# Moving the gate-times-up products of the seven-product up phases from GpSimd to the Vector engine, with the loop bounds of both engines redrawn

A Trainium2 kernel in raw Bass, reviewed for correctness before it was run.

## The reference

~~~python
import math
import jax, jax.numpy as jnp
from jax import lax
import numpy as np
D_MODEL = 1024
BATCH = 1
SEQ = 512
DEPTH = 2
N_A_LAYERS = DEPTH // 2
N_B_LAYERS = DEPTH - N_A_LAYERS
HEAD_DIM = 128
GDN_HEADS = 6
GDN_WIDTH = GDN_HEADS * HEAD_DIM
CONV_WIDTH = 4
CHUNK = 64
FOX_HEADS = 6
FOX_WIDTH = FOX_HEADS * HEAD_DIM
Q_BLOCK = 128
MEM_LEN = 256
MEM_HEADS = 4
MEM_HEAD_DIM = 64
MEM_WIDTH = MEM_HEADS * MEM_HEAD_DIM
MIX_WIDTH = GDN_WIDTH + MEM_WIDTH
A_IN_WIDTH = 4 * GDN_WIDTH + 2 * GDN_HEADS + MEM_WIDTH
B_IN_WIDTH = FOX_WIDTH + MEM_WIDTH
KV_WIDTH = 2 * FOX_WIDTH + FOX_HEADS
FFN_HIDDEN = 2816
EPS = 1e-6
NEG_INF = -1e30
kernel_name = "yoco_gdn_fox_macaron_memory"
def rmsnorm(x, gain):
    x32 = x.astype(jnp.float32)
    y = x32 * lax.rsqrt(jnp.mean(x32 * x32, axis=-1, keepdims=True) + EPS)
    return (y * gain.astype(jnp.float32)).astype(x.dtype)
def l2norm(x):
    x32 = x.astype(jnp.float32)
    return x32 * lax.rsqrt(jnp.sum(x32 * x32, axis=-1, keepdims=True) + EPS)
def swiglu(x, w_gate_up, w_down):
    gate, up = jnp.split(x @ w_gate_up, 2, axis=-1)
    return (jax.nn.silu(gate) * up) @ w_down
def causal_depthwise_conv(x, w):
    c = x.shape[-1]
    return lax.conv_general_dilated(
        x, w[:, None, :].astype(x.dtype), window_strides=(1,),
        padding=((CONV_WIDTH - 1, 0),), dimension_numbers=("NWC", "WIO", "NWC"),
        feature_group_count=c)
def chunk_gated_delta_rule(q, k, v, g, beta):
    bsz, s, h, dk = q.shape
    dv = v.shape[-1]
    n = s // CHUNK
    def chunks(t):
        return t.reshape(bsz, n, CHUNK, h, -1).transpose(0, 3, 1, 2, 4)
    q, k, v = chunks(q), chunks(k), chunks(v)
    g = g.reshape(bsz, n, CHUNK, h).transpose(0, 3, 1, 2)
    beta = beta.reshape(bsz, n, CHUNK, h).transpose(0, 3, 1, 2)
    g = jnp.cumsum(g, axis=-1)
    causal = jnp.tril(jnp.ones((CHUNK, CHUNK), dtype=bool))
    strict = jnp.tril(jnp.ones((CHUNK, CHUNK), dtype=bool), k=-1)
    gdiff = g[..., :, None] - g[..., None, :]
    decay = jnp.where(causal, jnp.exp(jnp.where(causal, gdiff, 0.0)), 0.0)
    k_beta = k * beta[..., None]
    lower = jnp.where(strict, jnp.einsum("bhnid,bhnjd->bhnij", k_beta, k) * decay, 0.0)
    system = lower + jnp.eye(CHUNK, dtype=jnp.float32)
    rhs = jnp.concatenate([v * beta[..., None], k_beta * jnp.exp(g)[..., None]], axis=-1)
    sol = lax.linalg.triangular_solve(system, rhs, left_side=True, lower=True,
                                      unit_diagonal=True)
    u_vals, w_keys = sol[..., :dv], sol[..., dv:]
    qk = jnp.where(causal, jnp.einsum("bhnid,bhnjd->bhnij", q, k) * decay, 0.0)
    g_last = g[..., -1]
    k_tail = k * jnp.exp(g_last[..., None] - g)[..., None]
    q_head = q * jnp.exp(g)[..., None]
    xs = tuple(jnp.moveaxis(t, 2, 0) for t in (q_head, qk, u_vals, w_keys, k_tail, g_last))
    def step(state, inp):
        q_c, qk_c, u_c, w_c, kt_c, gl_c = inp
        v_new = u_c - jnp.einsum("bhck,bhkv->bhcv", w_c, state)
        out = (jnp.einsum("bhck,bhkv->bhcv", q_c, state)
               + jnp.einsum("bhij,bhjv->bhiv", qk_c, v_new))
        state = (state * jnp.exp(gl_c)[..., None, None]
                 + jnp.einsum("bhck,bhcv->bhkv", kt_c, v_new))
        return state, out
    state0 = jnp.zeros((bsz, h, dk, dv), jnp.float32)
    _, out = lax.scan(step, state0, xs)
    return out.transpose(1, 0, 3, 2, 4).reshape(bsz, s, h, dv)
def gdn_mixer(u, w_in, conv_w, A_log, dt_bias, out_norm):
    bsz, s, _ = u.shape
    proj = u @ w_in
    o0 = 3 * GDN_WIDTH
    o1 = 4 * GDN_WIDTH
    qkv = proj[..., :o0]
    z = proj[..., o0:o1]
    a = proj[..., o1:o1 + GDN_HEADS]
    b = proj[..., o1 + GDN_HEADS:o1 + 2 * GDN_HEADS]
    q_mem = proj[..., o1 + 2 * GDN_HEADS:]
    qkv = jax.nn.silu(causal_depthwise_conv(qkv, conv_w))
    qkv = qkv.reshape(bsz, s, 3, GDN_HEADS, HEAD_DIM)
    q = l2norm(qkv[:, :, 0]) * (HEAD_DIM ** -0.5)
    k = l2norm(qkv[:, :, 1])
    v = qkv[:, :, 2].astype(jnp.float32)
    beta = jax.nn.sigmoid(b.astype(jnp.float32))
    g = -jnp.exp(A_log.astype(jnp.float32)) * jax.nn.softplus(
        a.astype(jnp.float32) + dt_bias.astype(jnp.float32))
    o = chunk_gated_delta_rule(q, k, v, g, beta)
    z = z.reshape(bsz, s, GDN_HEADS, HEAD_DIM).astype(jnp.float32)
    o = rmsnorm(o, out_norm) * jax.nn.silu(z)
    return o.reshape(bsz, s, GDN_WIDTH).astype(u.dtype), q_mem
def shared_fox_kv(h, kv_norm, kv_w, kv_b_f):
    bsz, s, _ = h.shape
    p = rmsnorm(h, kv_norm) @ kv_w
    k = p[..., :FOX_WIDTH].reshape(bsz, s, FOX_HEADS, HEAD_DIM)
    v = p[..., FOX_WIDTH:2 * FOX_WIDTH].reshape(bsz, s, FOX_HEADS, HEAD_DIM)
    log_f = jax.nn.log_sigmoid(p[..., 2 * FOX_WIDTH:].astype(jnp.float32)
                               + kv_b_f.astype(jnp.float32))
    c = jnp.cumsum(log_f, axis=1).transpose(0, 2, 1)
    return k, v, c
def forgetting_attention(q, k, v, c):
    bsz, s, h, d = q.shape
    nb = s // Q_BLOCK
    scale = d ** -0.5
    q_blocks = q.reshape(bsz, nb, Q_BLOCK, h, d).transpose(1, 0, 3, 2, 4)
    c_blocks = c.reshape(bsz, h, nb, Q_BLOCK).transpose(2, 0, 1, 3)
    key_pos = jnp.arange(s)
    def attend(args):
        q_i, c_i, i = args
        logits = jnp.einsum("bhqd,bshd->bhqs", q_i, k).astype(jnp.float32) * scale
        logits = logits + c_i[..., None] - c[:, :, None, :]
        q_pos = i * Q_BLOCK + jnp.arange(Q_BLOCK)
        causal = key_pos[None, :] <= q_pos[:, None]
        p = jax.nn.softmax(jnp.where(causal, logits, NEG_INF), axis=-1)
        return jnp.einsum("bhqs,bshd->bqhd", p.astype(v.dtype), v)
    out = lax.map(attend, (q_blocks, c_blocks, jnp.arange(nb)))
    return out.transpose(1, 0, 2, 3, 4).reshape(bsz, s, h * d).astype(q.dtype)
def memory_attention(q, mem_n, w_kv):
    bsz, s, _ = q.shape
    m = mem_n.shape[1]
    kv = mem_n @ w_kv
    k = kv[..., :MEM_WIDTH].reshape(bsz, m, MEM_HEADS, MEM_HEAD_DIM)
    v = kv[..., MEM_WIDTH:].reshape(bsz, m, MEM_HEADS, MEM_HEAD_DIM)
    q = q.reshape(bsz, s, MEM_HEADS, MEM_HEAD_DIM)
    logits = jnp.einsum("bqhd,bmhd->bhqm", q, k).astype(jnp.float32) * (MEM_HEAD_DIM ** -0.5)
    p = jax.nn.softmax(logits, axis=-1)
    out = jnp.einsum("bhqm,bmhd->bqhd", p.astype(v.dtype), v)
    return out.reshape(bsz, s, MEM_WIDTH)
def setup_inputs(seed: int = 0) -> dict:
    key = jax.random.key(seed)
    ks = iter(jax.random.split(key, 32))
    def nrm(shape, scale):
        return scale * jax.random.normal(next(ks), shape, jnp.float32)
    def gain(shape):
        return 1.0 + nrm(shape, 0.02)
    x = nrm((BATCH, SEQ, D_MODEL), 1.0)
    mem = nrm((BATCH, MEM_LEN, D_MODEL), 1.0)
    ffn1_norm = gain((DEPTH, D_MODEL))
    ffn1_w_gate_up = nrm((DEPTH, D_MODEL, 2 * FFN_HIDDEN), D_MODEL ** -0.5)
    ffn1_w_down = nrm((DEPTH, FFN_HIDDEN, D_MODEL), FFN_HIDDEN ** -0.5)
    mix_norm = gain((DEPTH, D_MODEL))
    ffn2_norm = gain((DEPTH, D_MODEL))
    ffn2_w_gate_up = nrm((DEPTH, D_MODEL, 2 * FFN_HIDDEN), D_MODEL ** -0.5)
    ffn2_w_down = nrm((DEPTH, FFN_HIDDEN, D_MODEL), FFN_HIDDEN ** -0.5)
    gdn_w_in = nrm((N_A_LAYERS, D_MODEL, A_IN_WIDTH), D_MODEL ** -0.5)
    gdn_conv = nrm((N_A_LAYERS, CONV_WIDTH, 3 * GDN_WIDTH), CONV_WIDTH ** -0.5)
    gdn_A_log = jnp.log(jax.random.uniform(next(ks), (N_A_LAYERS, GDN_HEADS),
                                           jnp.float32, 1.0, 16.0))
    dt = jnp.exp(jax.random.uniform(next(ks), (N_A_LAYERS, GDN_HEADS), jnp.float32,
                                    math.log(1e-3), math.log(1e-1)))
    gdn_dt_bias = dt + jnp.log(-jnp.expm1(-dt))
    gdn_out_norm = gain((N_A_LAYERS, HEAD_DIM))
    fox_w_in = nrm((N_B_LAYERS, D_MODEL, B_IN_WIDTH), D_MODEL ** -0.5)
    w_out = nrm((DEPTH, MIX_WIDTH, D_MODEL), MIX_WIDTH ** -0.5)
    mem_norm = gain((D_MODEL,))
    mem_w_kv = nrm((DEPTH, D_MODEL, 2 * MEM_WIDTH), D_MODEL ** -0.5)
    kv_norm = gain((D_MODEL,))
    kv_w = nrm((D_MODEL, KV_WIDTH), D_MODEL ** -0.5)
    kv_b_f = 2.0 + nrm((FOX_HEADS,), 0.1)
    final_norm = gain((D_MODEL,))
    return {"x": x, "mem": mem,
            "ffn1_norm": ffn1_norm, "ffn1_w_gate_up": ffn1_w_gate_up, "ffn1_w_down": ffn1_w_down,
            "mix_norm": mix_norm,
            "ffn2_norm": ffn2_norm, "ffn2_w_gate_up": ffn2_w_gate_up, "ffn2_w_down": ffn2_w_down,
            "gdn_w_in": gdn_w_in, "gdn_conv": gdn_conv, "gdn_A_log": gdn_A_log,
            "gdn_dt_bias": gdn_dt_bias, "gdn_out_norm": gdn_out_norm,
            "fox_w_in": fox_w_in, "w_out": w_out,
            "mem_norm": mem_norm, "mem_w_kv": mem_w_kv,
            "kv_norm": kv_norm, "kv_w": kv_w, "kv_b_f": kv_b_f,
            "final_norm": final_norm}
def reference(x, mem, ffn1_norm, ffn1_w_gate_up, ffn1_w_down, mix_norm,
              ffn2_norm, ffn2_w_gate_up, ffn2_w_down,
              gdn_w_in, gdn_conv, gdn_A_log, gdn_dt_bias, gdn_out_norm,
              fox_w_in, w_out, mem_norm, mem_w_kv, kv_norm, kv_w, kv_b_f, final_norm):
    bsz, s, _ = x.shape
    mem_n = rmsnorm(mem, mem_norm)
    h = x
    shared_k = shared_v = shared_c = None
    for l in range(DEPTH):
        h = h + 0.5 * swiglu(rmsnorm(h, ffn1_norm[l]), ffn1_w_gate_up[l], ffn1_w_down[l])
        u = rmsnorm(h, mix_norm[l])
        if l < N_A_LAYERS:
            main, q_mem = gdn_mixer(u, gdn_w_in[l], gdn_conv[l], gdn_A_log[l],
                                    gdn_dt_bias[l], gdn_out_norm[l])
        else:
            proj = u @ fox_w_in[l - N_A_LAYERS]
            q_fox = proj[..., :FOX_WIDTH].reshape(bsz, s, FOX_HEADS, HEAD_DIM)
            q_mem = proj[..., FOX_WIDTH:]
            main = forgetting_attention(q_fox, shared_k, shared_v, shared_c)
        mem_out = memory_attention(q_mem, mem_n, mem_w_kv[l])
        h = h + jnp.concatenate([main, mem_out], axis=-1) @ w_out[l]
        h = h + 0.5 * swiglu(rmsnorm(h, ffn2_norm[l]), ffn2_w_gate_up[l], ffn2_w_down[l])
        if l == N_A_LAYERS - 1:
            shared_k, shared_v, shared_c = shared_fox_kv(h, kv_norm, kv_w, kv_b_f)
    return rmsnorm(h, final_norm)
_drawn_inputs = setup_inputs
def setup_inputs(seed=0):
    import zlib
    import numpy as np
    out = dict(_drawn_inputs(seed))
    spreads = {}
    factors = {'ffn1_norm': 4.309,
     'mix_norm': 3.13,
     'ffn2_norm': 5.444,
     'gdn_out_norm': 5.521,
     'mem_norm': 8.0,
     'kv_norm': 7.985,
     'kv_b_f': 7.737,
     'final_norm': 2.75}
    for name, (base, spread) in spreads.items():
        noise = np.random.default_rng([zlib.crc32(name.encode()), seed]).standard_normal(out[name].shape)
        drawn = base * np.exp(spread * noise) if base else spread * noise
        out[name] = __import__('jax').numpy.asarray(drawn.astype(out[name].dtype))
    for name, factor in factors.items():
        out[name] = (out[name] * factor).astype(out[name].dtype)
    return out
~~~

## The kernel before

This version passed the check below.

Parts that the change does not touch are left out, as marked.

~~~python
import math
from contextlib import ExitStack
import concourse.bass as bass
from concourse import mybir
F32 = mybir.dt.float32
F32R = mybir.dt.float32r
ALU = mybir.AluOpType
ACT = mybir.ActivationFunctionType
AX_X = mybir.AxisListType.X
P = 128
D_MODEL = 1024
SEQ = 512
DEPTH = 2
HEAD = 128
HEADS = 6
WIDTH = HEADS * HEAD
CONV = 4
CHUNK = 64
MEM_LEN = 256
MEM_HEADS = 4
MEM_HEAD = 64
MEM_WIDTH = MEM_HEADS * MEM_HEAD
FFN = 2816
EPS = 1e-6
NEG_INF = -1e30
KT = D_MODEL // P
TT = SEQ // P
MT = MEM_LEN // P
NP = FFN // P
HALF = NP // 2
FULL_UNIT = KT * 2 * P
DOWN_UNIT = HALF * P
ROW_B = 32
G_FFN1, G_MIX, G_FFN2, G_KV, G_FINAL, G_MEM = 0, 2 * KT, 4 * KT, 6 * KT, 7 * KT, 8 * KT
G_OUT = 9 * KT
FIRST_GAINS = 2 * KT
GAINS = 9 * KT + 1
MEM_TOKENS_AFTER = (1, 2, 3, 4)
MEM_SUM_AFTER = 5
MEM_AFTER = (6, 7, 8, 9)
MEM_VALUES_AFTER = 10
HEAD_UNITS = 12
BLOCK = 32
BLOCKS = P // BLOCK
HEAD_PAIRS = HEADS // 2
CHUNKS = SEQ // CHUNK
SOLVES = HEAD_PAIRS * CHUNKS
SETS = ((0, 1), (2,))
GDN_MIX = MT + CHUNKS
K_UNITS, Q_UNITS, V_UNITS, QM_UNIT, Z_UNITS = (1, 2, 3), (4, 5, 6), (7, 8, 9), 10, (11, 12, 13)
FOX_STEPS = HEADS * TT
FRONT_PARTS = 4
FIRST_PARTS = 4
Z_TILES = len(Z_UNITS)
X_COLS = (0, 1, 2, 4, 6, 8)
X_LOADS = len(X_COLS) - 1
LAST_DOWN = "down3"
LAST_TILES = (range(0, 2), *(range(a, a + 4) for a in range(2, NP, 4)))
LAST_UNITS = len(LAST_TILES)
HALF_COLS = D_MODEL // 2
FILL_BEFORE, FILL_BETWEEN = 5, 4
FOX_START = {1: (12, 0), 2: (0, 4), 3: (2, 20)}
VALUES_BESIDE = (2, 4, 6, 8, 10, 12)
COLUMNS_BESIDE = 5
MEM_SCORES_BESIDE = 12
SEVEN = ("up1", "up2", "up3")
TOK = SEQ // 2
PAIRS = KT // 2
BLOCK_W = PAIRS * P
DIRECT_W = 3 * BLOCK_W
T4, T2, T3 = 0, 1, 2
S1, S2, S4, S3 = 0, 1, 2, 3
DONE = 5
T4_TILES, T2_TILES, T3_TILES, SUM_TILES, TAKEN_TILES = 2, 6, 10, 14, 18
FREE_TILES = 5
# ... lines 76 to 107 left out
def build_trunk(nc, mem, x, ffn1_norm, ffn1_gu, ffn1_down, mix_norm, ffn2_norm, ffn2_gu, ffn2_down,
# ... lines 109 to 126 left out
    with ExitStack() as ctx:
        def sem(name):
            return ctx.enter_context(nc.semaphore(name))
        base = (nc.sbuf_base + 63) // 64 * 64
        space = nc.sbuf_usable_end - base - 64
        ctx.enter_context(nc.sbuf_tensor("arena", [P, space // 4], F32))
# ... lines 133 to 168 left out
        PAIR_BYTES = 8224
# ... lines 170 to 191 left out
        TILE_B = SEQ * 4
# ... lines 193 to 260 left out
        g_spill = nc.dram_tensor("g_spill", (2, HEADS, SEQ), F32, kind="Internal").ap()
        low_spill = nc.dram_tensor("low_spill", (BLOCKS, SOLVES, BLOCK, BLOCK), F32, kind="Internal").ap()
        tri_spill, tri_t_spill = (nc.dram_tensor(n, (BLOCKS, SOLVES, BLOCK, BLOCK), F32, kind="Internal").ap()
                                  for n in ("tri_spill", "tri_t_spill"))
        FOX_DEEP = 6
# ... lines 266 to 287 left out
        c_spill = nc.dram_tensor("c_spill", (HEADS, SEQ), F32, kind="Internal").ap()
# ... lines 289 to 302 left out
        ps = ctx.enter_context(nc.psum_tensor("ps", [P, 8, SEQ], F32))
        CONSTS = 2
        MIXER_CONSTS = 3
        releases = {"kv0": 0}
        N_REL = KT - 1
        def tile_at(idx, n):
            if idx == 0 or n < T4_TILES:
                return n
# ... lines 311 to 423 left out
        def whole_first(name):
            return fed_by[name] in second_half
        def pair_step(feeder, kk, step):
            done = 0
            for name in SEVEN:
# ... lines 429 to 586 left out
        def _(pe):
# ... lines 588 to 701 left out
            def seven_first(name, u, g):
# ... lines 703 to 705 left out
                last_pair = PAIRS - 1
                def part(product, weights, operand, kk, first=False, last=False):
                    return seven_part(to[product], weights, operands(operand), kk, first=first, last=last)
                pe.wait_ge(direct_lo, NP * x + 1)
# ... lines 710 to 758 left out
            def down_tile(idx, u0, g0, hid_wait=None, i=0):
                for half in range(2):
# ... lines 761 to 764 left out
                    for c in range(HALF):
                        n = half * HALF + c
                        if hid_wait is not None:
                            pe.wait_ge(hid_ready, hid_wait + n + 1)
                        last = split_products(ps[:, bank_of(g0), :], w_hi[s][:, c * P:(c + 1) * P],
# ... lines 770 to 1374 left out
        def _(act):
# ... lines 1376 to 1396 left out
            def square(name, b, c, src, tokens=SEQ, looped=False):
                if not looped:
                    square_free(name, c)
                nc.scalar.activation(gate_up[:, b, 0, 0:tokens], src, ACT.Square).then_inc(sq_ready, 1)
            def bank_of(g0):
                return 2 * (g0 % 2)
# ... lines 1403 to 1446 left out
            def seven_lead_more(name, u, columns):
                x = seven_index(name)
                act.wait_ge(dve_sum, 2 * NP * x + 2)
                columns()
                sum_round(slot(u + 1), S2, S3, BLOCK_W).then_inc(sums_hi, 1)
# ... lines 1452 to 1460 left out
            for name in phases:
# ... lines 1462 to 1523 left out
                elif name == "up0":
                    def step(n, j, nu, i=0):
                        round_hi(u + nu + 2, i)
                        act.wait_ge(evac, g + nu + 1 + 2 * i)
                        nc.scalar.activation(gate_up[:, j, 0, :], gate_up[:, j, 0, :],
                                             ACT.Silu).then_inc(silu_ready, 1)
                        act.wait_ge(prod_ready, n + 1 + 2 * i)
                        at = n + 2 * i
                        nc.scalar.activation(hid_hi[:, bass.ds(at, 1), :], gate_up[:, j, 0:1, :],
# ... lines 1533 to 1559 left out
                elif kind == "up":
                    x = seven_index(name)
                    done = DONE * NP * x
                    def take_first(n, j, i=0, closed=1):
                        act.wait_ge(product_done, done + DONE * n + closed + 2 * DONE * i)
                        nc.scalar.activation(first_taken[:, j, :], ps[:, bank_of(g + n), 0:TOK],
                                             ACT.Copy).then_inc(part_taken, 2 if n == 1 and normed else 1)
                    def silu(n, j, i=0):
                        steps = 3 if n == 0 and normed else 0
                        act.wait_ge(gate_step, 4 * (NP * x + n + 1) + steps + 8 * i)
                        nc.scalar.activation(gate_up[:, j, 0, :], gate_up[:, j, 0, :],
                                             ACT.Silu).then_inc(silu_ready, 1)
                    def take_whole():
                        act.wait_ge(unit_done, u + 1)
# ... lines 1574 to 1576 left out
                    def last_sums(n, i=0):
                        act.wait_ge(pool_sum, 2 * (NP * x + n) + 2 + 4 * i)
                        act.wait_ge(dve_sum, 2 * (NP * x + n) + 2 + 4 * i)
                        act.wait_ge(unit_done, u + n + 2 * i)
                        sum_round(slot(u + 1), S4, S3 + 1, 2 * BLOCK_W).then_inc(hi_ready, 1)
                    def first_sums(n, product, i=0):
                        act.wait_ge(pool_sum, 2 * (NP * x + n) + 1 + 4 * i)
                        act.wait_ge(dve_sum, 2 * (NP * x + n) + 1 + 4 * i)
                        if n == 1 and normed:
                            sum_round(slot(u + 1), S1, S4, 0).then_inc(sums_hi, 3)
                        else:
                            act.wait_ge(product_done, product + 2 * DONE * i)
                            sum_round(slot(u + 1), S1, S4, 0).then_inc(sums_hi, 1)
                    def split_hi(n):
                        k = tile_at(idx, n)
                        act.wait_ge(prod_ready, NP * idx + n + 1)
                        if k == T4_TILES:
                            act.wait_ge(product_done, done + DONE * (NP - 1) + 2)
# ... lines 1595 to 1600 left out
                        if k == TAKEN_TILES:
                            act.wait_ge(evac, g + NP)
                        nc.scalar.activation(hid_hi[:, k, :], hid[:, k, :], ACT.Copy).then_inc(hid_hi_ready, 1)
                    def next_direct(n, i=0):
                        act.wait_ge(raw_in[slot(u + n + 1)], weights_landed(u + n + 1, i))
                        if n == 0:
                            act.wait_ge(product_done, done + 1)
                            direct_round(u, 1, slice(0, PAIRS - 1)).then_inc(direct_hi, 2 if normed else 1)
                            act.wait_ge(product_done, done + 2)
                            direct_round(u, 1, slice(PAIRS - 1, PAIRS)).then_inc(direct_hi, 1)
                        else:
                            act.wait_ge(product_done, done + DONE * n + 2 + 2 * DONE * i)
                            direct_round(u, n + 1, i=i).then_inc(direct_hi, 1)
                    def step(n, j, i=0, split=None):
                        at = done + DONE * n
                        if n:
# ... lines 1617 to 1697 left out
                elif kind == "down":
                    def step(m, j, i=0):
                        round_hi_4(u + 2 * m + 2, i)
                        if m < KT - 1:
# ... lines 1702 to 1987 left out
        def _(dve):
# ... lines 1989 to 2080 left out
            def second_sum(name, u, m, i=0, by=1):
                blocks, at = direct_blocks(slot(u + m)), 2 * (NP * seven_index(name) + m)
                dve.wait_ge(pool_sum, at + 1 + 4 * i)
                nc.vector.tensor_tensor(by_pair(sums[:, S2, :]), by_pair(sums[:, S1, :]), blocks[:, :, 1, :],
                                        ALU.subtract).then_inc(dve_sum, by)
                dve.wait_ge(dve_sum, at + 1 + 4 * i)
                nc.vector.tensor_tensor(by_pair(sums[:, S4, :]), blocks[:, :, 3, :], by_pair(sums[:, S2, :]),
                                        ALU.subtract).then_inc(dve_sum, 1)
            def direct_cut(u, m, pairs=slice(0, PAIRS)):
                return nc.vector.tensor_tensor(direct(w_lo, slot(u))[:, pairs],
# ... lines 2091 to 2125 left out
            for name in phases:
# ... lines 2127 to 2179 left out
                elif name == "up0":
# ... lines 2181 to 2187 left out
                    dve.wait_ge(tables, 3)
                    def step(n, j, nu, i=0):
                        dve.wait_ge(unit_done, u + nu + 1 + 2 * i)
                        scaled(gate_up[:, j], g + nu, 2, rstd[:])
                        cut_lo(u + nu + 2, i)
                        dve.wait_ge(hid_hi_ready, n + 1 + 2 * i)
                        at = n + 2 * i
                        nc.vector.tensor_tensor(hid_lo[:, bass.ds(at, 1), :], gate_up[:, j, 0:1, :],
                                                hid_hi[:, bass.ds(at, 1), :].bitcast(F32),
                                                ALU.subtract).then_inc(hid_ready, 1)
                    for n in range(HEAD_UNITS):
                        nu = first_up_unit(n)
                        step(n, n % 2, nu)
                        if n in MEM_TOKENS_AFTER:
                            for c in (2 * n - 2, 2 * n - 1):
# ... lines 2203 to 2225 left out
                    nu = first_up_unit(HEAD_UNITS)
                    with dve.Fori(0, (NP - HEAD_UNITS) // 2 - 1) as i:
                        for j in range(2):
                            step(HEAD_UNITS + j, j, nu + j, i)
                    for j in range(2):
                        step(NP - 2 + j, j, first_up_unit(NP - 2 + j))
                elif kind == "up":
                    x = seven_index(name)
                    done = DONE * NP * x
                    normed = fed_by[name] != "kv0"
                    def product_read(n, i=0):
                        if n >= 2:
                            dve.wait_ge(prod_ready, NP * idx + n - 1 + 2 * i)
                    def two_halves(a):
                        return a.rearrange("p (a n) -> p a n", a=2)
                    def steps_before(n):
                        return 4 * (NP * x + n) - (1 if n == 1 and normed else 0)
                    def partial_sums(n, j, i=0):
                        b = bank_of(g + n)
                        up, gate = gate_up[:, j, 1, :], gate_up[:, j, 0, :]
                        dve.wait_ge(part_taken, NP * x + n + 1 + 2 * i)
                        dve.wait_ge(product_done, done + DONE * n + 4 + 2 * DONE * i)
                        product_read(n, i)
                        nc.vector.tensor_tensor(two_halves(up), over_heads(first_taken[:, j, :], 2),
                                                two_halves(ps[:, b + 1, :]), ALU.add).then_inc(
                                                    gate_step, 4 if n == 1 and normed else 1)
                        dve.wait_ge(gate_step, steps_before(n) + 1 + 8 * i)
                        nc.vector.tensor_tensor(two_halves(gate), over_heads(up[:, TOK:], 2),
                                                two_halves(ps[:, b + 4, :]), ALU.add).then_inc(gate_step, 1)
                    def up_second(n, j, i=0):
                        dve.wait_ge(product_done, done + DONE * (n + 1) + 2 * DONE * i)
                        dve.wait_ge(gate_step, steps_before(n) + 2 + 8 * i)
                        nc.vector.tensor_tensor(gate_up[:, j, 1, TOK:], gate_up[:, j, 0, TOK:],
                                                ps[:, bank_of(g + n), TOK:], ALU.add).then_inc(gate_step, 1)
                    def gates(n, j, i=0):
                        gate = two_halves(gate_up[:, j, 0, :])
                        dve.wait_ge(unit_done, u + n + 1 + 2 * i)
                        dve.wait_ge(gate_step, steps_before(n) + 3 + 8 * i)
                        nc.vector.tensor_tensor(gate, gate, over_heads(ps[:, bank_of(g + n) + 5, 0:TOK], 2),
                                                ALU.add).then_inc(evac, 1)
                    def gate_scale(n, j, i=0):
                        dve.wait_ge(evac, g + n + 1 + 2 * i)
                        nc.vector.tensor_tensor(gate_up[:, j, 0, :], gate_up[:, j, 0, :], rstd[:],
                                                ALU.mult).then_inc(gate_step, 1)
                    def last_sums(n, i=0):
                        dve.wait_ge(hi_ready, u + n + 1 + 2 * i)
                        sum_cut(slot(u + 1), S4, S3 + 1, 2 * BLOCK_W, lo_ready)
                    def first_sums(n, i=0):
                        dve.wait_ge(sums_hi, (NP + 1) * x + n + 2 + 2 * i)
                        sum_cut(slot(u + 1), S1, S4, 0, sums_lo, by=3 if n == 1 and normed else 1)
                    def split_lo(n):
                        k = tile_at(idx, n)
                        dve.wait_ge(hid_hi_ready, NP * idx + n + 1)
                        nc.vector.tensor_tensor(hid_lo[:, k, :], hid[:, k, :], hid_hi[:, k, :].bitcast(F32),
                                                ALU.subtract).then_inc(hid_ready, 1)
                    def next_direct(n, i=0):
                        if n == 0:
                            dve.wait_ge(direct_hi, (NP + 1) * x + 2)
                            direct_cut(u, 1, slice(0, PAIRS - 1))
                        else:
                            dve.wait_ge(direct_hi, (NP + 1) * x + n + 3 + 2 * i)
                            direct_cut(u, n + 1).then_inc(direct_lo, 1)
                    def whole_step():
                        dve.wait_ge(direct_hi, (NP + 1) * x + 2)
                        direct_cut(u, 1, slice(0, PAIRS - 1))
                        dve.wait_ge(direct_hi, (NP + 1) * x + 3)
                        direct_cut(u, 1, slice(PAIRS - 1, PAIRS)).then_inc(direct_lo, 2)
                        second_sum(name, u, 1, by=3)
                        add_square(fed_by[name], KT - 1)
                        first_sums(1)
                    def step(n, j, i=0, split=None):
                        if n and not (n == 1 and normed):
                            gates(n - 1, 1 - j, i)
                        if n > 1 and not (n == 2 and normed):
                            gate_scale(n - 1, 1 - j, i)
                        if n:
                            last_sums(n, i)
                        if n == 2 and normed:
                            reciprocal_of_rms(fed_by[name], rstd[:])
                            gate_scale(0, 0)
                        if n == 0:
                            next_direct(0)
                        second_sum(name, u, n + 1, i)
                        if split is not None:
                            split_lo(split)
                        if n == 0:
                            dve.wait_ge(direct_hi, (NP + 1) * x + 3)
                            direct_cut(u, 1, slice(PAIRS - 1, PAIRS)).then_inc(direct_lo, 1)
                        else:
                            next_direct(n, i)
                        if n == 2 and normed:
                            gate_scale(1, 1)
                        if n == 1 and not normed:
                            gate_scale(0, 0)
                        if n == 0:
                            for b in range(2):
                                dve.wait_ge(kv_spilled[b], 16 * (HEADS // 2))
                        partial_sums(n, j, i)
                        first_sums(n + 1, i)
                        up_second(n, j, i)
                    tail = NP - 1 - FREE_TILES
                    if normed:
                        whole_step()
                    else:
                        step(0, 0)
                    for n in range(1, 4):
                        step(n, n % 2)
                    with dve.Fori(0, (tail - 4) // 2) as i:
                        for j in range(2):
                            step(4 + j, j, i)
                    for n in range(FREE_TILES):
                        step(tail + n, (tail + n) % 2, split=n)
                    gates(NP - 2, 0)
                    gate_scale(NP - 2, 0)
                    last_sums(NP - 1)
                    for n in range(FREE_TILES, FREE_TILES + PAIRS):
                        split_lo(n)
                    cut_lo(u + NP)
                    partial_sums(NP - 1, 1)
                    for n in range(FREE_TILES + PAIRS, FREE_TILES + 2 * PAIRS - 2):
                        split_lo(n)
                    up_second(NP - 1, 1)
                    gates(NP - 1, 1)
                    gate_scale(NP - 1, 1)
                    cut_lo(u + NP + 1)
                    for n in range(FREE_TILES + 2 * PAIRS - 2, NP):
                        split_lo(n)
                elif name == LAST_DOWN:
                    squares, norms = KT * sums_before[name], sums_before[name]
                    def half(x):
                        return slice(x * HALF_COLS, (x + 1) * HALF_COLS)
                    def add_residual(x, t):
                        if t < TT - 1:
                            dve.wait_ge(tile_done, Z_TILES + 3 + (TT - 1) * x + t + 1)
                        else:
                            dve.wait_ge(unit_done, u + LAST_UNITS * (x + 1))
                        dve.wait_ge(y_moved, KT)
                        dve.wait_ge(y_half_ready, 1)
                        nc.vector.scalar_tensor_tensor(y_tok[:, t, half(x)], ps[:, TT * x + t, :], y_half[:, t:t + 1],
                                                       y_tok[:, t, half(x)], op0=ALU.mult,
                                                       op1=ALU.add).then_inc(evac, 1)
                    def times_gain(x, t):
                        dve.wait_ge(gains_in, 16 * 7)
                        dve.wait_ge(evac, g + TT * x + t + 1)
                        nc.vector.tensor_tensor(y_out[:, t, half(x)], y_tok[:, t, half(x)], gain_b[:, half(x)],
                                                ALU.mult).then_inc(y_gained, 1)
                    def inverse(t):
                        dve.wait_ge(rms_ready, norms + t + 1)
                        nc.vector.reciprocal(y_rms[:, t:t + 1], y_rms[:, t:t + 1]).then_inc(rstd_ready, 1)
                    for n in range(2 * LAST_UNITS):
                        if n == LAST_UNITS:
                            for t in range(TT):
                                add_residual(0, t)
# ... lines 2379 to 2397 left out
                elif kind == "down":
                    def step(m, j, i=0):
                        dve.wait_ge(unit_done, u + 2 * m + 1 + 4 * i)
                        cut_lo(u + 2 * m + 2, 2 * i)
# ... lines 2402 to 2404 left out
                        if name == "down0":
                            nc.vector.scalar_tensor_tensor(
                                h[:, bass.ds(c, 1), :], tile, 0.5, h[:, bass.ds(c, 1), :], op0=ALU.mult,
                                op1=ALU.add).then_inc(evac, 1)
                        else:
                            half = gate_up[:, j, 1:2, :]
                            nc.vector.scalar_tensor_tensor(
                                half, tile, 0.5, rstd[:].rearrange("p (o n) -> p o n", o=1), op0=ALU.mult,
# ... lines 2413 to 2424 left out
                elif kind == "gdnin":
# ... lines 2426 to 2465 left out
                    def gate_columns():
# ... lines 2467 to 2470 left out
                        nc.vector.scalar_tensor_tensor(gate_exp[:, 0, :], key_log[:], -0.5, c, op0=ALU.mult,
                                                       op1=ALU.add).then_inc(columns_ready, 1)
                        nc.vector.tensor_tensor(gate_exp[:, 1, :], tail, key_log[:], ALU.subtract).then_inc(columns_ready, 1)
                        nc.vector.tensor_scalar(gate_exp[:, 2, :], key_log[:], 0.5, None,
                                                op0=ALU.mult).then_inc(columns_ready, 1)
# ... lines 2476 to 2787 left out
                elif kind == "foxin":
# ... lines 2789 to 2813 left out
                    for n in range(FOX_STEPS + 6):
# ... lines 2815 to 2848 left out
                        if n >= 9 and n % TT == 1:
                            hd = n // TT - 2
                            dve.wait_ge(mix_hi, GDN_MIX + hd + 1)
                            nc.vector.tensor_tensor(fox_lo[:, hd, :], ps[:, b1 + hd % 2, :],
                                                    fox_hi[:, hd, :].bitcast(F32), ALU.subtract).then_inc(mix_ready, 1)
        @block.gpsimd
        def _(pool):
            made = [0]
            def constant(ins):
                made[0] += 1
                ins.then_inc(consts, 1)
                pool.wait_ge(consts, made[0])
            constant(nc.gpsimd.memset(ident[:], 0.0))
            constant(nc.gpsimd.affine_select(out=ident[:], in_=ident[:], compare_op=ALU.not_equal, fill=1.0,
                                             base=0, pattern=[[-1, P]], channel_multiplier=1))
            def add_square(name, b, c, tokens=SEQ, i=0):
                done = KT * sums_before[name] + c
                pool.wait_ge(sq_ready, done + 1 + 2 * i)
                if done >= 1:
                    pool.wait_ge(sum_ready, done + 2 * i)
                nc.gpsimd.tensor_tensor(square_sum[:, 0:tokens], square_sum[:, 0:tokens],
                                        gate_up[:, b, 0, 0:tokens], ALU.add).then_inc(sum_ready, 1)
            def clear_sum(name):
                n = sums_before[name]
                pool.wait_ge(sum_done, n)
                nc.gpsimd.memset(square_sum[:], 0.0).then_inc(sum_zero, 1)
                pool.wait_ge(sum_zero, n)
            def first_sum(u, n, free, i=0, by=1):
                blocks = direct_blocks(slot(u + n))
                pool.wait_ge(raw_in[slot(u + n)], weights_landed(u + n, i))
                if free is not None:
                    pool.wait_ge(sums_lo, free + 2 * i)
                nc.gpsimd.tensor_tensor(by_pair(sums[:, S1, :]), blocks[:, :, 0, :], blocks[:, :, 2, :],
                                        ALU.add).then_inc(pool_sum, by)
            def third_sum(u, n, i=0):
                blocks = direct_blocks(slot(u + n))
                if n:
                    pool.wait_ge(lo_ready, u + n + 2 * i)
                nc.gpsimd.tensor_tensor(by_pair(sums[:, S3, :]), blocks[:, :, 1, :], blocks[:, :, 0, :],
                                        ALU.subtract).then_inc(pool_sum, 1)
            for name in phases:
                kind, idx = name[:-1], int(name[-1])
                u = first_unit[name]
                if name == "up0":
                    for n in range(HEAD_UNITS):
                        pool.wait_ge(silu_ready, n + 1)
                        nc.gpsimd.tensor_tensor(gate_up[:, n % 2, 0, :], gate_up[:, n % 2, 0, :],
                                                gate_up[:, n % 2, 1, :], ALU.mult).then_inc(prod_ready, 1)
                        if n in MEM_TOKENS_AFTER:
                            for c in (2 * n - 2, 2 * n - 1):
                                pool.wait_ge(mem_sq_ready, c + 1)
                                if c == 0:
                                    nc.gpsimd.tensor_copy(mem_sum[:], mem_sq[:, 0, :]).then_inc(mem_sum_ready, 1)
                                else:
                                    pool.wait_ge(mem_sum_ready, c)
                                    nc.gpsimd.tensor_tensor(mem_sum[:], mem_sum[:], mem_sq[:, c % 2, :],
                                                            ALU.add).then_inc(mem_sum_ready, 1)
                    with pool.Fori(0, (NP - HEAD_UNITS) // 2) as i:
                        for j in range(2):
                            pool.wait_ge(silu_ready, HEAD_UNITS + j + 1 + 2 * i)
                            nc.gpsimd.tensor_tensor(gate_up[:, j, 0, :], gate_up[:, j, 0, :],
                                                    gate_up[:, j, 1, :], ALU.mult).then_inc(prod_ready, 1)
                elif kind == "up":
                    x = seven_index(name)
                    sums_used = (NP + 1) * x
                    def product(n, j, i=0):
                        at = tile_at(idx, n) + 2 * i
                        pool.wait_ge(silu_ready, NP * idx + n + 1 + 2 * i)
                        nc.gpsimd.tensor_tensor(hid[:, bass.ds(at, 1), :], gate_up[:, j, 0:1, :],
                                                gate_up[:, j, 1:2, :], ALU.mult).then_inc(prod_ready, 1)
                    def after_second(n, i=0):
                        pool.wait_ge(dve_sum, 2 * (NP * x + n) + 2 + 4 * i)
                    def after_direct(n, i=0):
                        pool.wait_ge(direct_lo, NP * x + n + 1 + 2 * i)
                    def step(n, j, i=0):
                        if n or fed_by[name] == "kv0":
                            first_sum(u, n + 1, sums_used + n + 2, i)
                        if n == 2:
                            product(0, 0)
                        if n > 1:
                            after_second(n + 1, i)
                            product(n - 1, 1 - j, i)
                        after_direct(n + 1, i)
                        if n == 0 and whole_first(name):
                            after_second(1)
                        third_sum(u, n + 1, i)
                    for n in range(6):
                        step(n, n % 2)
                    with pool.Fori(0, (NP - 8) // 2) as i:
                        for j in range(2):
                            step(6 + j, j, i)
                    step(NP - 2, 0)
                    product(NP - 2, 0)
                    product(NP - 1, 1)
                elif kind == "down" and name != LAST_DOWN:
                    clear_sum(name)
                    with pool.Fori(0, KT // 2) as i:
                        for j in range(2):
                            add_square(name, j, j, i=i)
                elif kind == "gdnin":
                    pool.wait_ge(sum_done, sums_before[fed_by[name]])
                    pool.wait_ge(evac, first_group[name])
                    n_made = [0]
                    def constant2(ins):
                        n_made[0] += 1
                        ins.then_inc(mixer_consts, 1)
                        pool.wait_ge(mixer_consts, n_made[0])
                    constant2(nc.gpsimd.memset(gate_rows[:], 0.0))
                    constant2(nc.gpsimd.memset(restart[:], 1.0))
                    constant2(nc.gpsimd.memset(restart[:].rearrange("p (c t) -> p c t", t=CHUNK)[:, :, 0:1], 0.0))
                    assert n_made[0] == MIXER_CONSTS, n_made
                    n_steps = [0]
                    def tri_op(ins):
                        n_steps[0] += 1
                        ins.then_inc(tri_step, 1)
                        pool.wait_ge(tri_step, n_steps[0])
                    m = tri[0:BLOCKS * SOLVES]
                    def substitute(js):
                        for j in js:
                            below, done = BLOCK - 1 - j, j + 1
                            shape = [BLOCKS * SOLVES, below, done]
                            tmp = tri_tmp[0:BLOCKS * SOLVES, 0:below * done].rearrange("k (i c) -> k i c", c=done)
                            by_row = m[:, j, j + 1:BLOCK].rearrange("k (i o) -> k i o", o=1).broadcast_to(shape)
                            row = m[:, j:j + 1, 0:done].broadcast_to(shape)
                            tri_op(nc.gpsimd.tensor_tensor(tmp, by_row, row, ALU.mult))
                            rest = m[:, j + 1:BLOCK, 0:done]
                            tri_op(nc.gpsimd.tensor_tensor(rest, rest, tmp, ALU.subtract))
                    spread = decay[:].rearrange("p m (n i) -> p (m n) i", i=CHUNK)
                    pool.wait_ge(g_back, 32)
                    nc.gpsimd.affine_select(out=spread, in_=spread, compare_op=ALU.is_ge, fill=NEG_INF, base=CHUNK,
                                            pattern=[[0, SOLVES], [1, CHUNK]], channel_multiplier=-1).then_inc(decay_masked, 1)
                    pool.wait_ge(decay_masked, 1)
                    upper = spread[own(0)]
                    nc.gpsimd.affine_select(out=upper, in_=upper, compare_op=ALU.is_ge, fill=NEG_INF, base=0,
                                            pattern=[[0, SOLVES], [1, CHUNK]], channel_multiplier=-1).then_inc(decay_masked, 1)
                    pool.wait_ge(low_back, 16)
                    tri_op(nc.gpsimd.affine_select(out=m, in_=m, compare_op=ALU.not_equal, fill=1.0, base=0,
                                                   pattern=[[1, BLOCK], [-1, BLOCK]], channel_multiplier=0))
                    substitute(range(BLOCK - 1))
                    tri_op(nc.gpsimd.affine_select(out=m, in_=m, compare_op=ALU.is_ge, fill=0.0, base=0,
                                                   pattern=[[1, BLOCK], [-1, BLOCK]], channel_multiplier=0))
                    nc.gpsimd.tensor_copy(tri_t[0:BLOCKS * SOLVES],
                                          m.rearrange("k r c -> k c r")).then_inc(tri_t_ready, 1)
                    for a in range(HEAD_PAIRS):
                        pool.wait_ge(w_prod, a + 1)
                        col = gate_exp[:, 1, a * CHUNKS:(a + 1) * CHUNKS]
                        nc.gpsimd.tensor_tensor(k_tok[:, a], k_tok[:, a], over_columns(col, P),
                                                ALU.mult).then_inc(k_tail_ready, 1)
                    def scale_output(n):
                        pool.wait_ge(o_inv, n + 1)
                        nc.gpsimd.tensor_tensor(o_tok[n % 2][:], o_tok[n % 2][:], over_columns(o_rms[n % 2][:], P),
                                                ALU.mult).then_inc(o_scaled, 1)
                    for n in range(1, CHUNKS + 2):
                        if n < CHUNKS - 1:
                            pool.wait_ge(state_ready, 2 * n)
                            nc.gpsimd.tensor_tensor(state[(n + 1) % 2][:], state[n % 2][:],
                                                    last_g[:, :, n:n + 1].broadcast_to([P, HEADS, P]),
                                                    ALU.mult).then_inc(state_decayed, 1)
# ... lines 3007 to 3031 left out
_INS = ["mem", "x", "ffn1_norm", "ffn1_w_gate_up", "ffn1_w_down", "mix_norm", "ffn2_norm",
# ... lines 3033 to 3035 left out
PHASES = ["memtr0", "xtr0", "memkv0", "memkv1", "memvtr0", "up0", "down0", "gdnin0", "gdn0", "wout0",
          "up1", "down1", "kv0", "up2", "down2", "foxin0", "fox0", "wout1", "up3", "down3", "final0"]
def kernel(**inputs):
# ... lines 3039 to 3043 left out
    for name in _INS:
        a = np.ascontiguousarray(inputs[name])
        arrays[f"in_{name}"] = a
        args.append(nc.dram_tensor(f"in_{name}", a.shape, mybir.dt.from_np(a.dtype), kind="ExternalInput").ap())
    kv_spill = nc.dram_tensor("kv_spill", (P, 2 * HEADS, SEQ), F32, kind="Internal").ap()
    out = nc.dram_tensor("out_0", (1, SEQ, D_MODEL), F32, kind="ExternalOutput").ap()
# ... lines 3050 to 3053 left out
~~~

## The change

In up1, up2 and up3 the elementwise product that fills `hid` ran on GpSimd between its two weight-block sums. The change issues it on the Vector engine, inside the same steps that form the gates, so that GpSimd carries only `first_sum` and `third_sum`. The normed phases learn their scale only at step 2, so their first products are placed later by hand. Vector now unrolls steps 1 to 5 so that the tile index is linear inside its loop, and GpSimd shrinks to one leading step plus a plain loop.

~~~diff
--- before.py
+++ after.py
@@ -2251,8 +2251,13 @@
                                                     gate_step, 4 if n == 1 and normed else 1)
                         dve.wait_ge(gate_step, steps_before(n) + 1 + 8 * i)
                         nc.vector.tensor_tensor(two_halves(gate), over_heads(up[:, TOK:], 2),
                                                 two_halves(ps[:, b + 4, :]), ALU.add).then_inc(gate_step, 1)
+                    def product(n, j, i=0):
+                        at = tile_at(idx, n) + 2 * i
+                        dve.wait_ge(silu_ready, NP * idx + n + 1 + 2 * i)
+                        nc.vector.tensor_tensor(hid[:, bass.ds(at, 1), :], gate_up[:, j, 0:1, :],
+                                                gate_up[:, j, 1:2, :], ALU.mult).then_inc(prod_ready, 1)
                     def up_second(n, j, i=0):
                         dve.wait_ge(product_done, done + DONE * (n + 1) + 2 * DONE * i)
                         dve.wait_ge(gate_step, steps_before(n) + 2 + 8 * i)
                         nc.vector.tensor_tensor(gate_up[:, j, 1, TOK:], gate_up[:, j, 0, TOK:],
@@ -2305,8 +2310,10 @@
                             gate_scale(0, 0)
                         if n == 0:
                             next_direct(0)
                         second_sum(name, u, n + 1, i)
+                        if n > 1 and not (n in (2, 3) and normed):
+                            product(n - 1, 1 - j, i)
                         if split is not None:
                             split_lo(split)
                         if n == 0:
                             dve.wait_ge(direct_hi, (NP + 1) * x + 3)
@@ -2314,10 +2321,14 @@
                         else:
                             next_direct(n, i)
                         if n == 2 and normed:
                             gate_scale(1, 1)
+                            product(0, 0)
                         if n == 1 and not normed:
                             gate_scale(0, 0)
+                            product(0, 0)
+                        if n == 3 and normed:
+                            product(1, 1)
                         if n == 0:
                             for b in range(2):
                                 dve.wait_ge(kv_spilled[b], 16 * (HEADS // 2))
                         partial_sums(n, j, i)
@@ -2327,18 +2338,19 @@
                     if normed:
                         whole_step()
                     else:
                         step(0, 0)
-                    for n in range(1, 4):
+                    for n in range(1, 6):
                         step(n, n % 2)
-                    with dve.Fori(0, (tail - 4) // 2) as i:
+                    with dve.Fori(0, (tail - 6) // 2) as i:
                         for j in range(2):
-                            step(4 + j, j, i)
+                            step(6 + j, j, i)
                     for n in range(FREE_TILES):
                         step(tail + n, (tail + n) % 2, split=n)
                     gates(NP - 2, 0)
                     gate_scale(NP - 2, 0)
                     last_sums(NP - 1)
+                    product(NP - 2, 0)
                     for n in range(FREE_TILES, FREE_TILES + PAIRS):
                         split_lo(n)
                     cut_lo(u + NP)
                     partial_sums(NP - 1, 1)
@@ -2347,8 +2359,9 @@
                     up_second(NP - 1, 1)
                     gates(NP - 1, 1)
                     gate_scale(NP - 1, 1)
                     cut_lo(u + NP + 1)
+                    product(NP - 1, 1)
                     for n in range(FREE_TILES + 2 * PAIRS - 2, NP):
                         split_lo(n)
                 elif name == LAST_DOWN:
                     squares, norms = KT * sums_before[name], sums_before[name]
@@ -2910,37 +2923,23 @@
                                                     gate_up[:, j, 1, :], ALU.mult).then_inc(prod_ready, 1)
                 elif kind == "up":
                     x = seven_index(name)
                     sums_used = (NP + 1) * x
-                    def product(n, j, i=0):
-                        at = tile_at(idx, n) + 2 * i
-                        pool.wait_ge(silu_ready, NP * idx + n + 1 + 2 * i)
-                        nc.gpsimd.tensor_tensor(hid[:, bass.ds(at, 1), :], gate_up[:, j, 0:1, :],
-                                                gate_up[:, j, 1:2, :], ALU.mult).then_inc(prod_ready, 1)
-                    def after_second(n, i=0):
-                        pool.wait_ge(dve_sum, 2 * (NP * x + n) + 2 + 4 * i)
                     def after_direct(n, i=0):
                         pool.wait_ge(direct_lo, NP * x + n + 1 + 2 * i)
-                    def step(n, j, i=0):
+                    def after_second(n):
+                        pool.wait_ge(dve_sum, 2 * (NP * x + n) + 2)
+                    def step(n, i=0):
                         if n or fed_by[name] == "kv0":
                             first_sum(u, n + 1, sums_used + n + 2, i)
-                        if n == 2:
-                            product(0, 0)
-                        if n > 1:
-                            after_second(n + 1, i)
-                            product(n - 1, 1 - j, i)
                         after_direct(n + 1, i)
                         if n == 0 and whole_first(name):
                             after_second(1)
                         third_sum(u, n + 1, i)
-                    for n in range(6):
-                        step(n, n % 2)
-                    with pool.Fori(0, (NP - 8) // 2) as i:
+                    step(0)
+                    with pool.Fori(0, NP // 2 - 1) as i:
                         for j in range(2):
-                            step(6 + j, j, i)
-                    step(NP - 2, 0)
-                    product(NP - 2, 0)
-                    product(NP - 1, 1)
+                            step(1 + j, i)
                 elif kind == "down" and name != LAST_DOWN:
                     clear_sum(name)
                     with pool.Fori(0, KT // 2) as i:
                         for j in range(2):
~~~

## The check

The check is the build for the chip, then a run in the instruction-level simulator with its race detector on. The run must end, and the outputs must be finite and agree with the reference within bounds. The ways it can end:

A. it passes
B. a data race: two accesses to the same memory (SBUF, PSUM or DRAM) that nothing orders, a PSUM bank conflict among them
C. a semaphore race: a wait that different increments can meet, or an increment or clear that is not ordered with a wait and can change what the wait sees
D. deadlock or hang: instructions wait on each other for ever, whether the build finds the cycle, the simulator stops, or the run times out
E. NaN or inf turns up in an output or on the way
F. wrong values: finite, but they differ from the reference by more than the check allows
G. a read of memory that was never written or still holds another tile's data, or an access out of bounds
H. the build refuses the kernel: no space, an operand or instruction that the hardware rules do not allow, or a check of the builder such as low-precision accumulation
I. the chip stops the program with an error

## The review, before the run

**Products against tiles, the riskiest count.** `prod_ready` must rise by NP = 22 per up phase. The old Pool code issued `product(0, 0)` and `product(1)` at n = 2, `product(2)` at n = 3, and so on to 21.

The new Vector code, traced for up2 (`normed` false):
- n = 1 issues tile 0.
- n = 2 to 20 issue tiles 1 to 19 through `product(n - 1, 1 - j, i)`.
- The epilogue issues tiles 20 and 21, for 22 in all.

Traced for a normed phase. up1 runs first, and its `fed_by` is evidently `wout0`, not `kv0`:
- `whole_step()` and n = 1 issue nothing.
- n = 2: the general line is excluded by `not (n in (2, 3) and normed)`; the special case issues `product(0, 0)`.
- n = 3: the general line is excluded again; the special case issues `product(1, 1)`.
- n = 4: the general line issues `product(3, 1)`.
- n = 5 to 20 issue tiles 4 to 19; the epilogue issues 20 and 21.

Tile 2 is never issued. Excluding n = 3 drops `product(2, 0)`, and nothing restores it. The total is 2 + 17 + 2 = 21.

**What that does to the waits.**
- `product_read(n)` needs `NP * idx + n - 1`. At n = 4 the products 0, 1 and 3 give 3, which is enough. For every later n the count is exactly n - 1, so Vector does not stall in the loop.
- Tile 2's gate and up values in `gate_up[:, 0]` are overwritten by `partial_sums(4, 0)`. This is ordered after ACT's `silu(2)`, because `product(3)` waits for the fourth silu of the phase. No race arises.
- `split_hi(2)` waits for NP*idx + 3, which tile 3's product supplies. It then reads a `hid` tile not written in this phase. If the arena bytes were written by earlier phases, the value is stale but finite.
- `split_hi(NP - 1)` waits for `prod_ready >= NP * idx + NP`, which is 44 in up1. Pool contributed 22 in up0 and Vector gives 21, so the count stops at 43.
- ACT stays there. Vector's `split_lo(NP - 1)` waits for `hid_hi_ready`, so `hid_ready` stays short for the down1 products on PE. The next `prod_ready` increments are in up2, behind the stalled Vector stream. Nothing can release the wait.

**Checked and found safe.**
- Two engines increment `prod_ready`, but ACT waits for all of Pool's up0 increments before its up1 silus, and Vector's products wait for those silus.
- Vector loop: tail = 16, and (16 - 6)/2 = 5 trips cover steps 6 to 15. The tail covers 16 to 20.
- In-loop products cover tiles 5 to 14. The old Pool loop also used `tile_at` linearly from tile 5.
- Pool loop: step 0 plus 10 trips of two gives steps 0 to 20. The `sums_lo`, `direct_lo` and `lo_ready` thresholds all advance by 2 per trip.
- Dropping `after_second` for n > 1 is covered. Vector runs `second_sum(n + 1)` before `next_direct(n)`, so `direct_lo` implies it. The case n = 0 with `whole_first` is kept.
- S1 reuse still waits for `sums_lo`, and S3 reuse for `lo_ready`.
- Operands are SBUF on both inputs and the output. Dynamic `bass.ds` on Vector is already used in up0.
- The arithmetic is the same multiply, so numerics do not change.

**Less certain.** The placement of ACT's silu inside its step is not shown. A cycle with the new in-line Vector wait would also be a hang. If the skipped `hid` tile was never written, NaN or an uninitialised-read report could come before the hang. The arena is tight and earlier phases probably used those bytes.

**Least trust:** the exclusion `n in (2, 3) and normed` paired with the two hand-placed products.

Chances: A 2%, B 2%, C 2%, D 85%, E 3%, F 2%, G 3%, H 1%, I 0%.
Forecast: D.

## The result

The version read memory that it had not written, or went out of bounds.

~~~text
RuntimeError: Attempt to read data for sbuf tensor hid_72 (id: 30) accessed memory that's potentially conflicting with
  - g_lo_123 (line 141, 
~~~

## The repair

A later version passed the same check. Against the failing version:

~~~diff
--- before.py
+++ after.py
@@ -2305,35 +2305,35 @@
                             gate_scale(n - 1, 1 - j, i)
                         if n:
                             last_sums(n, i)
                         if n == 2 and normed:
                             reciprocal_of_rms(fed_by[name], rstd[:])
                             gate_scale(0, 0)
                         if n == 0:
                             next_direct(0)
                         second_sum(name, u, n + 1, i)
-                        if n > 1 and not (n in (2, 3) and normed):
+                        if n == 3 and normed:
+                            product(1, 1)
+                        if n > 1 and not (n == 2 and normed):
                             product(n - 1, 1 - j, i)
                         if split is not None:
                             split_lo(split)
                         if n == 0:
                             dve.wait_ge(direct_hi, (NP + 1) * x + 3)
                             direct_cut(u, 1, slice(PAIRS - 1, PAIRS)).then_inc(direct_lo, 1)
                         else:
                             next_direct(n, i)
                         if n == 2 and normed:
                             gate_scale(1, 1)
                             product(0, 0)
                         if n == 1 and not normed:
                             gate_scale(0, 0)
                             product(0, 0)
-                        if n == 3 and normed:
-                            product(1, 1)
                         if n == 0:
                             for b in range(2):
                                 dve.wait_ge(kv_spilled[b], 16 * (HEADS // 2))
                         partial_sums(n, j, i)
                         first_sums(n + 1, i)
                         up_second(n, j, i)
                     tail = NP - 1 - FREE_TILES
                     if normed:
                         whole_step()
~~~

## Which parts matter

Each of these was run through the same check:

- only the part of the repair at lines 2314 to 2314 (from `if n > 1 and not (n in (2, 3) and normed):`) of the failing version: failed with a data race ("RaceCondition: Single-core race (core 0) / WRITE(hid_72) without proper synchronization with prior op WRITE(hid_72) which is DVE instruction #463, but this WRITE is only synchronized with DVE instructions through #461. / Prior Instruction I-10315 : DVE TensorTensor wait:S[silu_ready]>=24 out=[dt.float32@hid_72_set+512:[[11264, 128], [1, 512]]] in=[dt.float32@gate_up_61_set+1024:[[2048, 128], [1, 512]], dt.float32@gate_up_61_set+1536:[[2048, 128], [1, 512]]] op=AluOpType.mult  update:S[prod_ready]++1")
- only the part of the repair at lines 2329 to 2330 (from `if n == 3 and normed:`) of the failing version: deadlocked ("DeadlockException: Deadlock detected! / simulate(): machine quiescent with 45 timeline(s) still parked — deadlock: /   core 0 I-10319: parked on SemWait { wait: SyncWait { sync_type: semaphore, id: 145, ant_name: Some("prod_ready"), wait_mode: sem_ge_imm, wait_value: Some(24), wait_reg: None }, receive_overhead_ns: 7 }")

## Why

**The fault.** Product number 2 (the third product) of up1 is never issued. The message names no phase, but up1 is the first phase the counts below lead to, and it is normed.

The general line `if n > 1 and not (n in (2, 3) and normed):` skips step 2 and step 3. The two hand-placed calls supply `product(0, 0)` at n = 2 and `product(1, 1)` at n = 3. Step 4 then issues `product(n - 1, 1 - j, i)`, which is product 3. Skipping step 3 removed product 2, and nothing puts it back.

**How the message comes about.** `prod_ready` stands at 22 after up0. Products 0, 1 and 3 raise it to 25.
- `split_hi(2)` waits for `NP * idx + n + 1`, which is 22 + 3 = 25. Product 3 meets that wait in place of product 2.
- ACT then reads `hid[:, k, :]` at `tile_at(idx, 2)`, the slot product 2 should have filled.
- For n from 3 to 20, the n + 1 increments that `split_hi(n)` needs are products 0, 1 and 3 to n + 1, so its own tile is written. Only this tile is bad; Vector's `split_lo(2)` would read it too, after ACT.

In the code shown, `hid` is written only by `product` under `kind == "up"`. up0 leaves its product in `gate_up` and writes `hid_hi` and `hid_lo` from there. So up1 is the first phase to write `hid`, and the missed slot still belongs to the tensor that used those bytes before. The tool names `g_lo_123` against `hid_72`, as the first entry of a list that is cut off.

**The hang that did not come first.** The phase can reach at most 22 + 21 = 43, while `split_hi(21)` waits for 44. Both reads are ACT's. `split_lo(n)` counts on `hid_hi_ready` in order of n, so the third split precedes the last. The read stops the run before the short count matters. The hang itself was not run.

**The repair.** It has two parts, and the runs show that each needs the other.
- The part at line 2314 issues `product(1, 1)` before the general line and narrows the exclusion to `n == 2`, so step 3 issues product 2. Alone it leaves the old `product(1, 1)` in place, and that call runs twice. The race report fits. The prior write waits for `silu_ready` 24 (22 + 1 + 1) and writes `hid` at +512, which is tile 1. The unordered later write is the duplicate.
- The part at lines 2329 to 2330 deletes the old call. Alone it leaves only product 0 issued by step 3, so `prod_ready` is 23. `product_read(3)`, inside `partial_sums` of step 3, needs 22 + 3 - 1 = 24. The next increment is `product(3, 1)` in step 4, later in the same Vector stream, so Vector waits on itself. The report's value 24 fits. It also fits ACT's `split_hi(1)`, and the engine is not printed.

Together the parts give 22 products in the order 0, 1, 2, and so on. That cures the fault: every tile is written, and the total reaches 44.

The order also matters. `product_read(3)` must mean that products 0 and 1 are done. Narrowing the exclusion while keeping only the late `product(1, 1)` would let products 0 and 2 meet it (not run). Adding `product(2, 0)` directly after the late `product(1, 1)` should also do (not run).

**Not settled.** The message is cut off and gives no tile or instruction. The placement of `hid` and `g_lo`, and the slot returned by `tile_at(idx, 2)`, are in lines left out. The race run stopped at a write in step 3, so by itself it does not show the bad read gone; the full repair's pass does.

## On a chip

It would do harm on a chip too (not run): the code has ACT split whatever bytes lie in the missed `hid` slot, and then wait for a `prod_ready` of 44 that cannot pass 43. The page "Debugging Trainium Hangs" of the Trainium skill lists an unsatisfiable semaphore wait among the causes of a hang; the counts rest on the code.

## The review in hindsight

The review named the cause, "Tile 2 is never issued", and the right reader, `split_hi(2)`, but chose D. The step that went wrong is "If the arena bytes were written by earlier phases, the value is stale but finite." It assumed that bytes written by some other tensor could be read through `hid` without complaint, and so let the run go on to the short count. The simulator refuses most reads of bytes that still belong to an earlier tile.

The later remark repeats this: a report could come first "If the skipped `hid` tile was never written", yet "earlier phases probably used those bytes". Use by another tensor is the refused case, not the safe one.

The code shown was enough. In it, up0 writes `gate_up`, `hid_hi` and `hid_lo` but never `hid`, so up1 is its first writer. The review's own thresholds put the read at 25 and the stall at 44, so the read comes first. The tile count, 21 against 22, was right and decided the cause.

## What to carry to other kernels

When calls in a software-pipelined loop are part general and part placed by hand, list the index each step issues and check that every index appears once: here one was missing, and one half of the repair alone issued one twice. A counting semaphore does not say which item was produced, so a skipped item's wait can be met by the next one, and its reader goes ahead. Once an item is missing, follow its first reader before the final count, and ask whether this tensor was the last to write those bytes; the simulator refuses most reads of another tensor's data in a shared arena.
